# A change to a kernel

A Trainium2 kernel in raw Bass. Each change is traced through the code before it is run; then its result is given, and at the end why.

## The inputs

From the reference program:

~~~python
D_MODEL = 1024
BATCH = 1
SEQ = 512
DEPTH = 2
A_HEADS = 16
A_KV_HEADS = 4
A_HEAD_DIM = 64
A_REP = A_HEADS // A_KV_HEADS
IDX_HEADS = 8
IDX_DIM = 64
IDX_TOPK_MAX = 256
Q_BLOCK = 128
A_Q = A_HEADS * A_HEAD_DIM
A_KV = A_KV_HEADS * A_HEAD_DIM
A_IN = A_Q + 2 * A_KV + IDX_HEADS * IDX_DIM + IDX_DIM + IDX_HEADS
A_SPLITS = (A_Q, A_Q + A_KV, A_Q + 2 * A_KV, A_Q + 2 * A_KV + IDX_HEADS * IDX_DIM,
            A_Q + 2 * A_KV + IDX_HEADS * IDX_DIM + IDX_DIM)
B_HEADS = 4
B_DK = D_MODEL // 2 // B_HEADS
B_DV = D_MODEL // B_HEADS
B_GATE_RANK = 16
B_GATE_TAU = 16.0
B_CHUNK = 64
B_QK = B_HEADS * B_DK
B_V = B_HEADS * B_DV
B_IN = 2 * B_QK + 2 * B_V + B_GATE_RANK
B_SPLITS = (B_QK, 2 * B_QK, 2 * B_QK + B_V, 2 * B_QK + 2 * B_V)
D_FF = 4 * D_MODEL
ROPE_THETA = 500000.0
ROT_DIM = A_HEAD_DIM // 4
LN_EPS = 1e-5
RMS_EPS = 1e-6
DN_ALPHA = (2 * DEPTH) ** 0.25
DN_BETA = (8 * DEPTH) ** -0.25
N_A_LAYERS = (DEPTH + 1) // 2
N_B_LAYERS = DEPTH // 2
DEPTH_2 = 1
def setup_inputs(seed=0):
    out = dict(first_inputs(seed))
    for name, value in second_inputs(seed + 1).items():
        if name != "x":
            out[name + "_2"] = value
    return out
def setup_inputs(seed=0):
    import zlib
    import numpy as np
    out = dict(_drawn_inputs(seed))
    spreads = {}
    factors = {'b_b_a': 5.668,
     'b_g_norm': 8.0,
     'norm_mix_g_2': 8.0,
     'q_norm_g_2': 8.0,
     'k_norm_g_2': 8.0,
     'conv_b_2': 200.0,
     'mlstm_norm_g_2': 31.79,
     'norm_ffn_g_2': 11.503,
     'final_norm_g_2': 22.954}
    for name, (base, spread) in spreads.items():
        noise = np.random.default_rng([zlib.crc32(name.encode()), seed]).standard_normal(out[name].shape)
        drawn = base * np.exp(spread * noise) if base else spread * noise
        out[name] = jnp.asarray(drawn.astype(out[name].dtype))
    for name, factor in factors.items():
        out[name] = (out[name] * factor).astype(out[name].dtype)
    return out
~~~

## The kernel

This version passes the check below. Parts that the changes do not touch are left out, as marked.

~~~python
from contextlib import ExitStack
import numpy as np
import concourse.bass as bass
from concourse import mybir
F = mybir.dt.float32
R = mybir.dt.float32r
I32 = mybir.dt.int32
U8 = mybir.dt.uint8
ALU = mybir.AluOpType
ACT = mybir.ActivationFunctionType
AX = mybir.AxisListType.X
P = 128
T = 4
SEQ = 512
D = 1024
ALPHA = 4.0 ** 0.25
BIG = 1e30
NRAW = 3
NHL = 2
CH = 2048
# ... lines 21 to 23 left out
C_ID, C_CB, C_CBT, C_ONE, C_INV, C_RC, C_RS = 0, 128, 256, 384, 512, 520, 776
# ... lines 25 to 48 left out
        self.sem, self.n, self.value = sem, 0, {}
    def up(self, *names):
        self.n += 1
        for name in names:
            self.value[name] = self.n
        return self.sem, 1
    def at(self, name):
        return self.sem, self.value.get(name, 0)
    def now(self):
        return self.sem, self.n
# ... lines 59 to 63 left out
    def wait_ge(self, sem, value):
        if value > self.seen.get(sem.name, 0):
            self.seen[sem.name] = value
            self.engine.wait_ge(sem, value)
class Count:
    def wait_ge(self, sem, value):
        return self
    def then_inc(self, sem, by):
        return self
# ... lines 73 to 77 left out
class Banks:
    def __init__(self):
        self.of, self.read = {}, {}
        self.restart()
    def restart(self):
        self.order, self.user, self.before = list(range(8)), [None] * 8, {}
    def take(self, name, hold=False):
        b = self.order.pop(0)
        if not hold:
            self.order.append(b)
        self.before[name], self.user[b], self.of[name] = self.user[b], name, b
        return b
    def drop(self, name):
        self.order.append(self.of[name])
    def free(self, name, sem):
        return self.read.get(self.before[name], (sem, 0))
# ... lines 94 to 104 left out
    def take(self, prepare, look=1):
        i = self.used
        while i in self.ada_of:
            i += 1
        self.used = i + 1
        self.reach(prepare, look)
        return i
    def reach(self, prepare, look):
        ahead = self.used - 1
        for _ in range(look):
# ... lines 115 to 126 left out
    for _ in range(n):
        yield
def tick(jobs, n=1):
    for _ in range(n):
# ... lines 131 to 142 left out
def weight_plan(a_w_in, a_w_o, b_w_in, b_w_o, mlp_w_up, mlp_w_down, w_ada_2, w_in_2, w_out_2, w_gate_2, w_up_2, w_down_2):
    chunks, slot_of, ada_of, mixed = [], {}, {}, []
    turn = []
# ... lines 146 to 226 left out
def program(nc, x, positions, a_w_in, a_w_o, b_w_in, b_w_a2, b_b_a, b_g_norm, b_w_o, ln_mix_g, ln_mix_b,
# ... lines 228 to 231 left out
    with ctx:
        def sb(name, shape, dt=F):
            return ctx.enter_context(nc.sbuf_tensor(name, shape, dt))
        def sem(name):
            return ctx.enter_context(nc.semaphore(name))
# ... lines 237 to 239 left out
        raw = sb("raw", [P, NRAW, CH])
        wh = sb("wh", [P, NHL, CH], R)
        wl = sb("wl", [P, NHL, CH], R)
        with nc.sbuf_tensor("rz", [P, T, 1024], F) as rz:
# ... lines 244 to 248 left out
        C = sb("C", [P, C_END])
# ... lines 250 to 259 left out
        rot = sb("rot", [P, 2, T, 16])
# ... lines 261 to 272 left out
        with nc.sbuf_tensor("A", [P, 13344], F) as A:
# ... lines 274 to 279 left out
        bank = [ctx.enter_context(nc.psum_tensor(f"bank{i}", [P, 512], F)) for i in range(8)]
        s_gemm = Signal(sem("s_gemm"))
        s_turn = Signal(sem("s_turn"))
        s_mm = Signal(sem("s_mm"))
        s_high = Signal(sem("s_high"))
        s_xhigh = Signal(sem("s_xhigh"))
        s_act = Signal(sem("s_act"))
        s_low = Signal(sem("s_low"))
# ... lines 288 to 290 left out
        s_step = Signal(sem("s_step"))
        s_plow = Signal(sem("s_plow"))
        s_pool = Signal(sem("s_pool"))
# ... lines 294 to 299 stand in the diff
        G_WA2, G_M2, G_QK, G_FIN = 5, 9, 11, 12
        banks = Banks()
        chunks, slot_of, ada_of, mixed, core2 = weight_plan(a_w_in, a_w_o, b_w_in, b_w_o, mlp_w_up, mlp_w_down, w_ada_2, w_in_2, w_out_2,
                                            w_gate_2, w_up_2, w_down_2)
        slots = [(wh[:, 0], wl[:, 0]), (wh[:, 1], wl[:, 1]), (wh2, wl2), (wh3, wl3), (wal[:, 0], wal[:, 1])]
        last_in, slot_before = {}, {}
        for i, slot in slot_of.items():
# ... lines 307 to 313 stand in the diff
            return s_raw[i % NRAW], 16 * (i // NRAW + 1)
        def col(n, width):
            return small[:, n:n + width]
        ident = C[:, C_ID:C_ID + P]
# ... lines 318 to 353 left out
        qT = A[:, 0:4096].rearrange("p (j s) -> p j s", j=8)
# ... lines 355 to 358 left out
        bias = A[:, 7168:9216].rearrange("p (t n) -> p t n", t=T)
        tmp = A[:, 9216:11264].rearrange("p (t n) -> p t n", t=T)
# ... lines 361 to 367 left out
        PB1 = [rz[:, i // 2, 512 * (i % 2):512 * (i % 2) + 512] for i in range(8)]
        LAG = {"A": 3, "B": 2}
        PT1 = [kd, gb[:, :].rearrange("p (t n) -> p t n", t=T)]
# ... lines 371 to 416 left out
        def tensor_program(pe):
# ... lines 418 to 422 left out
            def parts(i):
                nk, ncol = chunks[i][1:3]
                H, L = (v[:, 0:nk * ncol].rearrange("p (k n) -> p k n", k=nk) for v in slots[slot_of[i]])
                return H, L, nk, ncol
            def turn(key, src, nt, ready):
                for j in range(nt):
                    b = banks.take((key, j))
                    w.wait_ge(*banks.free((key, j), s_act.sem))
                    w.wait_ge(*ready)
                    for t in range(T):
                        step = pe.transpose(bank[b][:, t * P:(t + 1) * P], src[:, t, j * P:(j + 1) * P], ident)
                    step.then_inc(*s_turn.up((key, j)))
            def gemm_tok(key, n, x_key, ticks=0, last_ticks=None, after=None, before=None, x_ready=None):
# ... lines 436 to 438 left out
                while k0 < 8:
# ... lines 440 to 443 left out
                    H, L, nk, ncol = parts(i)
                    assert ncol == n, (ncol, n)
# ... lines 446 to 457 stand in the diff
                            pe.matmul(o, X, L[:, k, :], start=False, stop=False)
                            step = pe.matmul(o, Y, H[:, k, :], start=False, stop=kk == 7)
                        names = [(key, t)] if k0 + nk == 8 else []
# ... lines 461 to 463 left out
                        if k0 + nk == 8:
# ... lines 465 to 468 left out
                    k0 += nk
            def gemm_T(key, x_key, ticks=0, at_end=None):
                i = cur.take(skip)
                H, L, nk, ncol = parts(i)
                assert nk == 8
                n = min(P, ncol)
                w.wait_ge(*low_of(i))
                for j in range(max(1, ncol // P)):
                    o = bank[banks.take((key, j))][0:n, :]
                    w.wait_ge(*banks.free((key, j), s_act.sem))
# ... lines 479 to 491 left out
            def panel_row(key, hi, lo, k0, ready, nk, first, i, t):
                for c in range(2):
                    H, L = parts(i[c])[0:2]
# ... lines 495 to 533 left out
            def turn_alone(key, t, src, ready):
                for q in range(2):
                    name = (key, "alone", t, q)
                    b = banks.take(name)
                    w.wait_ge(*banks.free(name, s_act.sem))
                    w.wait_ge(*ready)
                    for k in range(4 * q, 4 * q + 4):
                        step = pe.transpose(bank[b][:, (k % 4) * P:(k % 4) * P + P], src[:, k * P:(k + 1) * P], ident)
                    step.then_inc(*s_turn.up(name, *([(key, "row", t)] if q else [])))
            def cross(row_key, hi, lo, k0, k_ready, nk, first, x_key, groups, src, ready):
                i = [cur.take(skip, len(groups) + 1), cur.take(skip, 0)]
                def row(t):
                    panel_row(row_key, hi, lo, k0, k_ready, nk, first, i, t)
                def turned(t):
                    turn_row(x_key, t, src(t), ready(t))
                row(0)
                row(1)
                turned(0)
                row(2)
                turned(1)
                row(3)
                taken = [(key, cur.take(skip)) for key in groups]
                for p in range(2):
                    cols = slice(256 * p, 256 * p + 256)
                    for key, i in taken if p == 0 else taken[2:] + taken[:2]:
                        H, L, nk_, ncol = parts(i)
                        n, nj = min(P, ncol), max(1, ncol // P)
                        if p == 0:
                            w.wait_ge(*low_of(i))
                            for j in range(nj):
                                banks.take((key, j), True)
                                w.wait_ge(*banks.free((key, j), s_act.sem))
                        for k in range(8):
                            w.wait_ge(*s_xlow.at((x_key, p, k)))
                            for j in range(nj):
                                o = bank[banks.of[key, j]][0:n, cols]
                                c = slice(j * P, j * P + n)
                                pe.matmul(o, H[:, k, c], xh[:, k, cols], start=k == 0, stop=False)
                                pe.matmul(o, L[:, k, c], xh[:, k, cols], start=False, stop=False)
                                step = pe.matmul(o, H[:, k, c], xl[:, k, cols], start=False, stop=k == 7)
                                if p and k == 7:
                                    step.then_inc(*s_gemm.up((key, j), *([("chunk", i)] if j == nj - 1 else [])))
                            if p == 0 and k == 3 and key in groups[:2]:
                                turned(2 if key == groups[0] else 3)
                        if p:
                            for j in range(nj):
                                banks.drop((key, j))
            def first_half(key, hi, lo, ready, look=1):
# ... lines 582 to 584 left out
                for c in range(2):
                    i = cur.take(skip, look if c else 1)
                    H, L, nk, ncol = parts(i)
# ... lines 588 to 598 left out
            def first_by_pairs(key, x_key, src, ready):
                i = [cur.take(skip), cur.take(skip, 2)]
                for p in range(2):
                    for c in range(2):
                        H, L, nk, ncol = parts(i[c])
# ... lines 604 to 626 left out
            def down(key, n, nf, last=False, look=1):
# ... lines 628 to 630 left out
                else:
                    for c in range(2):
                        i = cur.take(skip, look if c else 1)
                        H, L, nk, ncol = parts(i)
# ... lines 635 to 653 left out
            def attend(key, bufs, PTs, qv, kv_, vv_, nheads, grp, causal, q_ready):
                N = nheads * T // 2
# ... lines 656 to 672 left out
                def turn_p(i):
                    n = width(i // 2 % T)
                    b = banks.take((key, "p", i))
                    w.wait_ge(*banks.free((key, "p", i), s_act.sem))
                    w.wait_ge(*(s_pool if by_pool(key, i) else s_step).at((key, "norm", i)))
                    for kb in range(n // P):
                        step = pe.transpose(bank[b][:, kb * P:(kb + 1) * P], bufs[i % NB][:, kb * P:(kb + 1) * P], ident)
                    step.then_inc(*s_turn.up((key, "p", i)))
                def outs(j, g):
                    if g == 0:
                        banks.take((key, "o", j), True)
                        w.wait_ge(*banks.free((key, "o", j), s_act.sem))
# ... lines 685 to 689 left out
                    for kb in range(last + 1):
                        c = slice(max(kb, 2 * g) * P if causal else 2 * g * P, (2 * g + 2) * P)
                        for p in range(2):
                            step = pe.matmul(o[64 * p:64 * p + 64, c], vv_(kb, (2 * j + p) // grp), PTs[p][:, kb, c],
                                             start=kb == 0, stop=kb == last)
                    step.then_inc(*s_mm.up((key, "o", j, g)))
# ... lines 696 to 715 stand in the diff
            gemm_T("ik", "x")
            b = banks.take("ikT")
            w.wait_ge(*banks.free("ikT", s_act.sem))
            w.wait_ge(*s_act.at(("ik", 0)))
            for t in range(T):
                step = pe.transpose(bank[b][:, t * 72:(t + 1) * 72], ikf[:, t * P:(t + 1) * P], ident[0:72, 0:72])
            step.then_inc(*s_turn.up("ikT"))
            turn("iqT", tmp, 4, s_step.at("rot iq"))
            turn("ikT2", kd1, 1, s_step.at("rot ik"))
            for t in range(1, T):
                n = P * (t + 1)
                for hh in range(8):
                    half = slice(64 * (hh % 2), 64 * (hh % 2) + 64)
                    b = banks.take(("index", t, hh))
                    w.wait_ge(*banks.free(("index", t, hh), s_act.sem))
# ... lines 731 to 734 left out
            def later(key, src, ready):
                yield from idle(3)
                turn(key, src, 4, ready)
            gemm_tok("kv", 512, "x", 3)
            jobs.append(later("kT", kd, s_pool.at("rot k")))
            gemm_tok(("q", 0), 512, "x", 2)
            jobs.append(later(("qT", 0), tmp, s_pool.at("rot q")))
            gemm_tok(("q", 1), 512, "x", 2)
            drain(jobs)
            def a_ready(hd):
# ... lines 745 to 751 stand in the diff
                return lambda t: s_act.at((x_key, "row", t))
            first_half("o1", xh, xl, lambda k: s_xlow.at(("A", "o", k)), 3)
            cross("o1", xh, xl, 4, lambda k: s_xlow.at(("A", "o", k)), 4, False, "x1", [("m1", "up", 0, 0), ("m1", "up", 0, 1)], rows, normed("x1"))
            mlp("m1", "x1", 3)
            cross(("m1", "down", 7), uh[:, 1], ul[:, 1], 0, lambda f: s_xlow.at(("m1", "u", 7)), 4, True, "x2", [("qk", 0), ("qk", 1), "al"], rows, normed("x2"))
            for q in range(4):
                b = banks.take(("zz", q))
                w.wait_ge(*banks.free(("zz", q), s_act.sem))
# ... lines 760 to 764 left out
            def levels():
                for i in range(len(UNITS) + 4):
                    if 0 <= i - 3 < len(UNITS):
# ... lines 768 to 770 left out
                        w.wait_ge(*banks.free(("lv", i - 3), s_act.sem))
# ... lines 772 to 857 left out
            for t in range(T):
# ... lines 859 to 862 left out
                for k in range(8):
                    H, L = parts(i[k // 4])[0:2]
# ... lines 865 to 922 left out
            def gate_products():
                W = [parts(i) for i in Wo]
                for t in range(T):
                    b = banks.take(("og", t), True)
                    w.wait_ge(*banks.free(("og", t), s_act.sem))
                    for k in range(8):
                        H, L = W[k // 4][0:2]
# ... lines 930 to 939 left out
            def memory():
# ... lines 941 to 950 left out
                for m, (hh, d) in enumerate(MEM):
# ... lines 952 to 963 left out
                    for tt in range(2):
# ... lines 965 to 970 left out
                        for t in (2 * tt, 2 * tt + 1):
                            src = list(range(0, t + 1) if d == 0 else range(t, T))
# ... lines 973 to 996 left out
            for t in range(T):
                for j in range(4):
# ... lines 999 to 1002 left out
                    if t == T - 1:
                        step.then_inc(*s_turn.up(("ymT", j)))
# ... lines 1005 to 1019 left out
        def scalar_program(act):
            w = Waits(act)
            cur = Cursor(chunks, ada_of, core2)
            jobs = []
            def high(i):
# ... lines 1025 to 1030 stand in the diff
                if lent.get(i) == "o1":
                    w.wait_ge(*s_mm.at(("A", "o", 7, 1)))
                elif lent.get(i) == "o2":
                    w.wait_ge(*s_turn.at(("y", "row", T - 1)))
                elif lent.get(i) == "o3":
                    w.wait_ge(*s_turn.at(("ymT", 3)))
                act.activation(slots[slot_of[i]][0][:, 0:n], raw[:, i % NRAW, 0:n], ACT.Copy).then_inc(*s_high.up(i))
            def turned_to(key, nt, dst):
                for j in range(nt):
                    w.wait_ge(*s_turn.at((key, j)))
                    act.activation(dst[:, j, :], bank[banks.of[key, j]][:, :], ACT.Copy).then_inc(*s_act.up((key, j)))
                    banks.read[key, j] = s_act.at((key, j))
            def gemm_tok(key, n, evict, ticks=0, last_ticks=None, first=None):
                k0 = 0
                while k0 < 8:
# ... lines 1046 to 1048 left out
                    nk = chunks[cur.take(high)][1]
# ... lines 1050 to 1101 left out
            def cross(x_key, gain, shift, n_groups):
                cur.take(high, n_groups + 1)
                cur.take(high, 0)
                def row(t):
                    w.wait_ge(*s_row.at((x_key, "mrs", t)))
                    act.activation(h[:, t, :], h[:, t, :], ACT.Identity, bias=mrs[:, t:t + 1],
                                   scale=ln_rs[:, t:t + 1]).then_inc(*s_act.up((x_key, "row", t)))
                row(0)
                row(1)
                row(2)
                half(x_key, 0, gain, shift)
                row(3)
                half(x_key, 1, gain, shift)
                for _ in range(n_groups):
                    cur.take(high)
# ... lines 1117 to 1133 left out
            def mlp(key, look):
                def evict(j, ps, n, q):
# ... lines 1136 to 1141 left out
                    if n > 1:
                        w.wait_ge(*s_gemm.at((key, "u read", n - 2)))
                    act.activation(uh[:, n % 2, i, :], rb[:, i, :], ACT.Copy).then_inc(*s_xhigh.up((key, "u", n, i)))
# ... lines 1145 to 1152 left out
                cur.owed.clear()
            def attend(key, bufs, PTs, nheads, causal, emit, pt1_ready):
                N = nheads * T // 2
# ... lines 1156 to 1162 stand in the diff
                            hd = 2 * j + i % 2
                            pb = bufs[i % NB][:, 0:P * (t + 1) if causal else SEQ]
                            w.wait_ge(*s_step.at((key, "max", i)))
                            act.activation(pb, pb, ACT.Exp, bias=nmx[:, hd, t:t + 1], scale=-1.0,
                                           accum_out=sm[:, hd, t:t + 1]).then_inc(*s_act.up((key, "exp", i)))
                    g = u - lag
                    if 0 <= g < N:
                        j, t = g // T, g % T
                        n = P * (t + 1) if causal else SEQ
                        w.wait_ge(*s_turn.at((key, "p", 2 * g)))
                        if j:
                            w.wait_ge(*s_mm.at((key, "o", j - 1, t // 2)))
# ... lines 1175 to 1181 stand in the diff
                        emit(j, bank[banks.of[key, "o", j]][:, :])
                    yield
            for t in range(T):
                for q in range(2):
                    name = ("x", "alone", t, q)
                    w.wait_ge(*s_turn.at(name))
                    act.activation(xh[:, 4 * q:4 * q + 4, t * P:(t + 1) * P], bank[banks.of.get(name, 0)][:, :].rearrange("p (k s) -> p k s", k=4),
                                   ACT.Copy).then_inc(*s_xhigh.up(("x", t, q)))
# ... lines 1190 to 1199 left out
            w.wait_ge(*s_turn.at("ikT"))
            for q in range(2):
                act.activation(kd1[:, :, q * 64:(q + 1) * 64], pi[:, :, 0:64], ACT.Copy).then_inc(*s_act.up())
# ... lines 1203 to 1232 left out
            def emit_a(j, ps):
# ... lines 1234 to 1290 left out
            def chunks_of_gla():
# ... lines 1292 to 1295 left out
                for c in range(4):
                    for f in range(2):
# ... lines 1298 to 1302 left out
                        for q in (2 * f, 2 * f + 1):
                            o = bank[banks.of["go", c, f]][:, (q % 2) * 256:(q % 2) * 256 + 256]
                            dst = gv[:, c, q * 256:(q + 1) * 256]
# ... lines 1306 to 1444 left out
            def memory():
# ... lines 1446 to 1452 left out
                for m, (hh, d) in enumerate(MEM):
                    for s in range(T):
                        yield
                        o0, o1 = ((s + 1) * P, SEQ) if d == 0 else (0, s * P)
# ... lines 1457 to 1515 left out
            for n in range(len(FG) + 1):
                if n < len(FG):
                    for q in range(FG[n][1] // 2):
# ... lines 1519 to 1523 left out
                        def evict_up(j, ps):
# ... lines 1525 to 1529 left out
                            act.activation(uh[:, n % 2, 2 * q + j, :], ub[:, 2 * (nu % 4) + j, :], ACT.Copy).then_inc(*s_xhigh.up(("m3", "u", nu, j)))
# ... lines 1531 to 1545 left out
        def vector_program(dve):
            w = Waits(dve)
            cur = Cursor(chunks, ada_of, core2)
            jobs = []
# ... lines 1550 to 1556 stand in the diff
                    if kt == 0:
                        w.wait_ge(*(s_mm.at(("ada", r - 1)) if r else s_mm.at(("A", "o", 7, 1))))
                        if r == 2:
                            w.wait_ge(*s_turn.at(("y", "row", T - 1)))
                        w.wait_ge(*s_step.at("cond"))
                        step = dve.tensor_scalar(acc, rw, cond[:, 0:1], None, ALU.mult)
                    else:
                        w.wait_ge(*s_low.at(("ada", r, kt - 1)))
                        step = dve.scalar_tensor_tensor(acc, rw, cond[:, kt:kt + 1], acc, ALU.mult, ALU.add)
                    step.then_inc(*s_low.up(i, ("ada", r, kt), ("ada", r)))
# ... lines 1567 to 1572 stand in the diff
                k0 = 0
                while k0 < 8:
                    if k0 and last_ticks is not None:
                        drain(jobs)
                        ticks = last_ticks
                    nk = chunks[cur.take(low)][1]
                    for t in range(T):
                        if k0 + nk == 8 and evict:
                            evict(t)
                        tick(jobs, ticks)
                    k0 += nk
            def gemm_T(key, evict=None, ticks=0, at_end=None):
                ncol = chunks[cur.take(low)][2]
# ... lines 1586 to 1629 left out
            def cross(row_key, x_key, n_groups, evict):
                cur.take(low, n_groups + 1)
                cur.take(low, 0)
                def column(t, c):
                    row_column(row_key, t, c, evict)
                def scale(t):
                    row_scale(x_key, t)
                    w.wait_ge(*s_row.now())
                    dve.scalar_tensor_tensor(mrs[:, t:t + 1], mv[:, t, 0:1], -1.0, ln_rs[:, t:t + 1], ALU.mult,
                                             ALU.mult).then_inc(*s_row.up((x_key, "mrs", t)))
                for t in range(T - 1):
                    column(t, 0)
                    column(t, 1)
                    scale(t)
                for k in range(4):
                    split(x_key, 0, k)
                column(T - 1, 0)
                split(x_key, 0, 4)
                split(x_key, 0, 5)
                column(T - 1, 1)
                split(x_key, 0, 6)
                split(x_key, 0, 7)
                scale(T - 1)
                for k in range(8):
                    split(x_key, 1, k)
                for _ in range(n_groups):
                    cur.take(low)
# ... lines 1657 to 1696 left out
            def residual(h_ready):
                def evict(t, c, ps, name):
                    hv = h[:, t, c * 512:(c + 1) * 512]
                    w.wait_ge(*h_ready(t))
                    dve.scalar_tensor_tensor(hv, hv, ALPHA, ps, ALU.mult, ALU.add).then_inc(*s_row.up(name))
                    banks.read[name] = s_row.at(name)
                return evict
# ... lines 1704 to 1751 left out
            def rotary(name, view, nh):
                ta = gb[:, 0:nh * 16 * T].rearrange("p (t g k) -> p t g k", t=T, k=16)
                tb = gb[:, 512:512 + nh * 16 * T].rearrange("p (t g k) -> p t g k", t=T, k=16)
                cv = cosd.unsqueeze(2).broadcast_to([P, T, nh, 16])
                sv = sind.unsqueeze(2).broadcast_to([P, T, nh, 16])
                dve.tensor_tensor(ta, view[:, :, :, 0:16], cv, ALU.mult).then_inc(*s_step.up())
                dve.tensor_tensor(tb[:, :, :, 0:8], view[:, :, :, 8:16], sv[:, :, :, 0:8], ALU.mult).then_inc(*s_step.up())
                dve.tensor_tensor(tb[:, :, :, 8:16], view[:, :, :, 0:8], sv[:, :, :, 8:16], ALU.mult).then_inc(*s_step.up())
                w.wait_ge(*s_step.now())
                dve.tensor_tensor(view[:, :, :, 0:16], ta, tb, ALU.add).then_inc(*s_step.up(name))
            def attend(key, bufs, PTs, nheads, causal, emit, pt1_ready):
                N = nheads * T // 2
                NB = len(bufs)
# ... lines 1765 to 1771 stand in the diff
                        for i in (2 * u, 2 * u + 1):
                            hd = 2 * j + i % 2
# ... lines 1774 to 1776 left out
                            if i >= NB:
                                w.wait_ge(*s_turn.at((key, "p", i - NB)))
                            if causal:
                                w.wait_ge(*s_step.at(("bias", t)))
                                dve.tensor_tensor_reduce(pb, bank[b][:, 0:n], bias[:, t, 0:n], -0.125, 3e38, ALU.add, ALU.min,
# ... lines 1782 to 1798 left out
                    g = u - lag
                    if 0 <= g < N:
# ... lines 1801 to 1803 left out
                        w.wait_ge(*s_turn.at((key, "p", i)))
# ... lines 1805 to 1808 left out
                                w.wait_ge(*r)
                        dve.tensor_copy(PTs[1][:, 0:n // P, t * P:(t + 1) * P],
# ... lines 1811 to 1817 stand in the diff
                        emit(j, bank[banks.of[key, "o", j]][:, :])
                        banks.read[key, "o", j] = s_xlow.at((key, "o", j))
                    yield
            for t in range(T):
                for q in range(2):
                    name, c = ("x", "alone", t, q), slice(t * P, (t + 1) * P)
                    w.wait_ge(*s_xhigh.at(("x", t, q)))
                    dve.tensor_tensor(xl[:, 4 * q:4 * q + 4, c], bank[banks.of.get(name, 0)][:, :].rearrange("p (k s) -> p k s", k=4),
                                      xh[:, 4 * q:4 * q + 4, c].bitcast(F), ALU.subtract).then_inc(
                                          *s_xlow.up(("x", t, q), *([("x", k) for k in range(4 * q, 4 * q + 4)] if t == T - 1 else [])))
                    banks.read[name] = s_xlow.at(("x", t, q))
                if t in (0, 3):
                    cur.make(low)
# ... lines 1831 to 1854 left out
            dve.tensor_scalar(sind[:, :, 0:8], sind[:, :, 8:16], -1.0, None, ALU.mult).then_inc(*s_step.up("rot"))
# ... lines 1856 to 1869 left out
            for t in range(1, T):
                n = P * (t + 1)
                s_ = bias[:, t, 0:n]
                for hh in range(8):
                    r, w_ = rel[n_rel % 4], iw[:, t, hh:hh + 1]
# ... lines 1875 to 1877 left out
                    else:
                        w.wait_ge(*s_step.now())
                        dve.scalar_tensor_tensor(s_, r[:, 0:n], w_, s_, ALU.mult, ALU.add).then_inc(*s_step.up(("index", n_rel)))
# ... lines 1881 to 1884 left out
            dve.tensor_copy(bias[:, 0, 0:P], CB).then_inc(*s_step.up(("bias", 0)))
            def top_k():
                for t in range(1, T):
                    n = P * (t + 1)
                    s_, w_ = bias[:, t, 0:n], picked[:, 0:n]
                    src = s_
                    w.wait_ge(*s_step.at(("scored", t)))
                    for r in range(16):
                        if r:
                            w.wait_ge(*s_step.at(("replaced", t, r - 1)))
                        dve.max(m8[:, :], src).then_inc(*s_step.up())
                        w.wait_ge(*s_step.now())
                        dve.match_replace(w_, m8[:, :], src, -3e38).then_inc(*s_step.up(("replaced", t, r)))
# ... lines 1898 to 1917 stand in the diff
            mlp("m1", "x1", 2, 3)
            cross(("m1", "down", 7), "x2", 3, add_down("m1", 7))
            for q in range(4):
                w.wait_ge(*s_mm.at(("zz", q)))
                dve.tensor_scalar(zz[:, q, :], bank[banks.of["zz", q]][:, :], BA[:, q:q + 1], None, ALU.add).then_inc(*s_step.up(("zz", q)))
                banks.read["zz", q] = s_step.at(("zz", q))
            cur.take(low)
# ... lines 1925 to 1931 left out
            dve.scalar_tensor_tensor(zz, zz, 0.0, z2, ALU.min, ALU.subtract).then_inc(*s_step.up())
# ... lines 1933 to 1942 left out
            def levels():
                for i in range(len(UNITS) + 4):
                    g = i - 2
                    if 0 <= g < len(UNITS) and UNITS[g][1] < 7:
# ... lines 1947 to 1949 left out
                        w_, q4, k4 = blk(wb[g % 4], s), blk(gq[:, :, cs], s), blk(gk_[:, :, cs], s)
# ... lines 1951 to 2201 left out
            def memory():
# ... lines 2203 to 2217 left out
                for m, (hh, d) in enumerate(MEM):
                    for s in range(T):
                        yield
                        c0 = s * P if d == 0 else 0
                        o0, o1 = ((s + 1) * P, SEQ) if d == 0 else (0, s * P)
# ... lines 2223 to 2384 left out
        def gpsimd_program(pool):
            w = Waits(pool)
            def rotary(name, view, nh):
                ta = gb[:, 0:nh * 16 * T].rearrange("p (t g k) -> p t g k", t=T, k=16)
                tb = gb[:, 512:512 + nh * 16 * T].rearrange("p (t g k) -> p t g k", t=T, k=16)
                cv = cosd.unsqueeze(2).broadcast_to([P, T, nh, 16])
                sv = sind.unsqueeze(2).broadcast_to([P, T, nh, 16])
                pool.tensor_tensor(ta, view[:, :, :, 0:16], cv, ALU.mult).then_inc(*s_pool.up())
                pool.tensor_tensor(tb[:, :, :, 0:8], view[:, :, :, 8:16], sv[:, :, :, 0:8], ALU.mult).then_inc(*s_pool.up())
                pool.tensor_tensor(tb[:, :, :, 8:16], view[:, :, :, 0:8], sv[:, :, :, 8:16], ALU.mult).then_inc(*s_pool.up())
                w.wait_ge(*s_pool.now())
                pool.tensor_tensor(view[:, :, :, 0:16], ta, tb, ALU.add).then_inc(*s_pool.up(name))
            def attend(key, bufs, nheads, causal):
                NB = len(bufs)
                rc = att[:, 2, 0:nheads, :]
                for i in range(nheads * T):
                    if not by_pool(key, i):
                        continue
                    hd, t = 2 * (i // (2 * T)) + i % 2, i // 2 % T
                    pb = bufs[i % NB][:, 0:P * (t + 1) if causal else SEQ]
                    w.wait_ge(*s_step.at((key, "rc", i)))
                    pool.tensor_scalar(pb, pb, rc[:, hd, t:t + 1], None, ALU.mult).then_inc(*s_pool.up((key, "norm", i)))
# ... lines 2407 to 2409 left out
            def low(i):
                n = chunks[i][1] * chunks[i][2]
                H, L = slots[slot_of[i]]
# ... lines 2413 to 2419 stand in the diff
            rotary("rot k", kd.rearrange("p t (g k) -> p t g k", k=64), 8)
            low(6)
            low(7)
            w.wait_ge(*s_act.at((("q", 0), T - 1)))
# ... lines 2424 to 2429 stand in the diff
            w.wait_ge(*s_row.at(("x1", "h", T - 1)))
            load_two(ln_mlp_g[0], ln_mlp_b[0])
            w.wait_ge(*s_gemm.at((("m1", "down", 7), T - 1, 1)))
            pool.dma_start(wa2, b_w_a2[0]).then_inc(s_gb, 16)
            for i, (c, n) in enumerate(UNITS):
# ... lines 2435 to 2437 left out
                cs = slice(c * P, (c + 1) * P)
                bv = bb[:, :, cs].rearrange("p h (n two s) -> p h n two s", two=2, s=s)
                ref = bv[:, :, :, 0, s - 1:s].broadcast_to([P, 4, 64 // s, s])
                w_ = wb[i % 4].rearrange("p h (n two s) -> p h n two s", two=2, s=s)
# ... lines 2442 to 2444 left out
                pool.tensor_tensor(w_[:, :, :, 1, :], bv[:, :, :, 1, :], ref, ALU.subtract).then_inc(*s_pool.up())
                pool.tensor_tensor(w_[:, :, :, 0, :], ref, bv[:, :, :, 0, :], ALU.subtract).then_inc(*s_pool.up(("lv", i)))
# ... lines 2447 to 2455 left out
            attend("B", PB2, 8, False)
            w.wait_ge(*s_step.at(("ym", T - 1)))
            pool.dma_start(fg, final_norm_g_2.partition_broadcast(P)).then_inc(s_gb, 16)
        def sync_program(sp):
            w = Waits(sp)
# ... lines 2461 to 2466 stand in the diff
                sp.dma_start(h[:, t, :], x[0, t * P:(t + 1) * P, :]).then_inc(s_h[t], 16)
                if t == 0:
                    fetch(0)
            fetch(1)
            for dst, src in small_loads:
                sp.dma_start(dst, src).then_inc(s_in, 16)
            fetch(2)
            for i in range(NRAW, core2):
                w.wait_ge(*low_of(i - NRAW))
                fetch(i)
            w.wait_ge(*s_mm.at("middle"))
            for i in range(core2, len(chunks)):
                w.wait_ge(*low_of(i - NRAW))
                fetch(i)
            for t in range(T):
                w.wait_ge(*s_row.at(("out", t)))
                sp.dma_start(out[0, t * P:(t + 1) * P, :], facc[:, t, :]).then_inc(s_out, 16)
            sp.wait_ge(s_out, 16 * T)
# ... lines 2485 to 2492 left out
        def _(e):
            tensor_program(e)
        @block.scalar
        def _(e):
            scalar_program(e)
        @block.vector
        def _(e):
            vector_program(e)
        @block.gpsimd
        def _(e):
            gpsimd_program(e)
        @block.sync
        def _(e):
# ... lines 2506 to 2534 left out
~~~

## The check

Each version is built for the chip and then run in the instruction-level simulator with its race detector on. The run must end, and the outputs must be finite and agree with the reference within bounds. A version can fail by a data race, a semaphore race, a deadlock, NaN or inf, wrong values, a read of memory that it has not written, or a refusal by the build. The simulator fills memory that was never written with NaN and refuses most reads of bytes that still belong to an earlier tile.

## Change 1, to the kernel above

~~~diff
--- before.py
+++ after.py
@@ -294,6 +294,7 @@
         s_raw = [sem(f"s_raw{i}") for i in range(NRAW)]
         s_h = [sem(f"s_h{t}") for t in range(T)]
         s_in = sem("s_in")
+        s_first = sem("s_first")
         s_gb = sem("s_gb")
         s_out = sem("s_out")
         signals = [s_gemm, s_turn, s_mm, s_high, s_xhigh, s_act, s_low, s_xlow, s_xhalf, s_row, s_step, s_plow, s_pool]
@@ -307,7 +308,7 @@
             slot_before[i] = last_in.get(slot)
             last_in[slot] = i
         lent = {i: key for i0, key in zip(mixed, ("o1", "o2", "o3")) for i in (i0 + 2, i0 + 3)}
-        pool_low = (4, 5, 6, 7, 8)
+        pool_low = (5, 6, 7, 8)
         def low_of(i):
             return (s_plow if i in pool_low else s_low).at(i)
         def landed(i):
@@ -446,12 +447,14 @@
                     for t in range(T):
                         if before and k0 == 0:
                             before(t)
-                        w.wait_ge(*low_of(i))
+                        w.wait_ge(*(low_of(i) if i else s_low.at("first")))
                         o = bank[banks.of[key, t]][:, 0:n]
                         if k0 == 0:
                             w.wait_ge(*banks.free((key, t), s_act.sem))
                         for k in range(nk):
                             kk = k0 + k
+                            if k == nk // 2:
+                                w.wait_ge(*low_of(i))
                             w.wait_ge(*s_xlow.at(x_ready(t, kk) if x_ready else (x_key, kk)))
                             X, Y = xh[:, kk, t * P:(t + 1) * P], xl[:, kk, t * P:(t + 1) * P]
                             pe.matmul(o, X, H[:, k, :], start=kk == 0, stop=False)
@@ -696,20 +699,32 @@
                     if g:
                         banks.drop((key, "o", j))
                 lag = LAG[key]
-                for u in range(N + lag + 2):
+                for u in range(N + lag + 3):
                     if u < N:
                         scores(u)
                     g = u - lag
                     if 0 <= g < N:
                         turn_p(2 * g)
                         turn_p(2 * g + 1)
-                    g = u - lag - 1
+                    g = u - lag - 2
                     if 0 <= g < N and g % 2:
                         outs(g // T, g % T // 2)
                     yield
+            def warm(n):
+                b = banks.take(("warm", n))
+                w.wait_ge(*banks.free(("warm", n), s_act.sem))
+                w.wait_ge(s_h[0], 16)
+                for _ in range(n):
+                    step = pe.transpose(bank[b][:, 0:P], ident, ident)
+                step.then_inc(*s_turn.up(("warm", n)))
+                banks.read["warm", n] = s_turn.at(("warm", n))
             def x_turned(t):
+                if t == 0:
+                    warm(14)
                 for u in ((0, 1), (2,), (3,), ())[t]:
                     turn_alone("x", u, h[:, u], (s_h[u], 16 if u else 32))
+                    if u == 0:
+                        warm(26)
             for i in range(2):
                 cur.make(skip)
             gemm_tok("iq", 512, "x", before=x_turned, x_ready=lambda t, k: ("x", t, k // 4))
@@ -745,7 +760,7 @@
                 return [s_act.at((("qT", hd // 8), 3)), s_act.at(("kT", 3)), s_act.at(("kv", T - 1))]
             for n, _ in enumerate(attend("A", PB1, PT1, qT, kT, lambda kb, g: vt[:, kb, g * 64:g * 64 + 64], 16, 4, True, a_ready)):
                 if n == 3:
-                    turn(("qT", 1), tmp, 4, s_step.at("rot q1"))
+                    turn(("qT", 1), tmp, 4, s_pool.at("rot q1"))
             def rows(t):
                 return h[:, t]
             def normed(x_key):
@@ -1025,6 +1040,12 @@
                 if i in ada_of:
                     return
                 n = chunks[i][1] * chunks[i][2]
+                if i == 0:
+                    w.wait_ge(s_first, 16)
+                    act.activation(wh[:, 0, 0:n // 2], raw[:, 0, 0:n // 2], ACT.Copy).then_inc(*s_high.up("first"))
+                    w.wait_ge(*landed(i))
+                    act.activation(wh[:, 0, n // 2:n], raw[:, 0, n // 2:n], ACT.Copy).then_inc(*s_high.up(i))
+                    return
                 w.wait_ge(*landed(i))
                 if slot_before[i] is not None:
                     w.wait_ge(*s_gemm.at(("chunk", slot_before[i])))
@@ -1156,7 +1177,7 @@
                 NB = len(bufs)
                 nmx, sm = att[:, 0, 0:nheads, :], att[:, 1, 0:nheads, :]
                 lag = LAG[key]
-                for u in range(N + lag + 2):
+                for u in range(N + lag + 3):
                     if u < N:
                         j, t = u // T, u % T
                         for i in (2 * u, 2 * u + 1):
@@ -1175,7 +1196,7 @@
                         copy_to((key, "pt", 2 * g), PTs[0][:, 0:n // P, t * P:(t + 1) * P],
                                 bank[banks.of[key, "p", 2 * g]][:, 0:n].rearrange("p (k q) -> p k q", q=P))
                         banks.read[key, "p", 2 * g] = s_act.at((key, "pt", 2 * g))
-                    g = u - lag - 1
+                    g = u - lag - 2
                     if 0 <= g < N and g % T == T - 1:
                         j = g // T
                         w.wait_ge(*s_mm.at((key, "o", j, 1)))
@@ -1550,7 +1571,10 @@
             def low(i):
                 if i in pool_low:
                     return
-                w.wait_ge(*landed(i))
+                if i == 0:
+                    w.wait_ge(s_first, 16)
+                else:
+                    w.wait_ge(*landed(i))
                 if i in ada_of:
                     r, kt = ada_of[i] // 8, ada_of[i] % 8
                     rw = raw[:, i % NRAW, :]
@@ -1567,6 +1591,14 @@
                     return
                 n = chunks[i][1] * chunks[i][2]
                 H, L = slots[slot_of[i]]
+                if i == 0:
+                    c = slice(0, n // 2)
+                    w.wait_ge(*s_high.at("first"))
+                    dve.tensor_tensor(L[:, c], raw[:, 0, c], H[:, c].bitcast(F), ALU.subtract).then_inc(*s_low.up("first"))
+                    c = slice(n // 2, n)
+                    w.wait_ge(*s_high.at(i))
+                    dve.tensor_tensor(L[:, c], raw[:, 0, c], H[:, c].bitcast(F), ALU.subtract).then_inc(*s_low.up(i))
+                    return
                 w.wait_ge(*s_high.at(i))
                 dve.tensor_tensor(L[:, 0:n], raw[:, i % NRAW, 0:n], H[:, 0:n].bitcast(F), ALU.subtract).then_inc(*s_low.up(i))
             def gemm_tok(key, evict=None, ticks=0, last_ticks=None):
@@ -1765,7 +1797,7 @@
                 w.wait_ge(*s_step.now())
                 nmx, sm, rc = (att[:, q, 0:nheads, :] for q in range(3))
                 lag = LAG[key]
-                for u in range(N + lag + 2):
+                for u in range(N + lag + 3):
                     if u < N:
                         j, t = u // T, u % T
                         n = P * (t + 1) if causal else SEQ
@@ -1811,7 +1843,7 @@
                                         bank[banks.of[key, "p", i]][:, 0:n].rearrange("p (k q) -> p k q", q=P)).then_inc(
                                             *s_step.up((key, "pt", i)))
                         banks.read[key, "p", i] = s_step.at((key, "pt", i))
-                    g = u - lag - 1
+                    g = u - lag - 2
                     if 0 <= g < N and g % T == T - 1:
                         j = g // T
                         w.wait_ge(*s_xhigh.at((key, "o", j)))
@@ -1898,20 +1930,15 @@
                         src = w_
                         yield
                     w.wait_ge(*s_step.at(("replaced", t, 15)))
-                    dve.tensor_tensor(s_, w_, s_, ALU.is_equal).then_inc(*s_step.up())
-                    w.wait_ge(*s_step.now())
-                    dve.tensor_scalar(s_, s_, -BIG, None, ALU.mult).then_inc(*s_step.up(("bias", t)))
+                    dve.tensor_scalar(s_, w_, -1e38, -BIG, ALU.is_gt, ALU.mult).then_inc(*s_step.up(("bias", t)))
             jobs.append(top_k())
             gemm_tok("kv", None, 3)
             gemm_tok(("q", 0), None, 2)
             gemm_tok(("q", 1), None, 2)
-            w.wait_ge(*s_act.at((("q", 1), T - 1)))
-            w.wait_ge(*s_pool.at("rot q"))
-            rotary("rot q1", tmp.rearrange("p t (g k) -> p t g k", k=64), 8)
             drain(jobs)
             def emit_a(j, ps):
                 dve.tensor_tensor(xl[:, j, :], ps, xh[:, j, :].bitcast(F), ALU.subtract).then_inc(*s_xlow.up(("A", "o", j)))
-            for _ in attend("A", PB1, PT1, 16, True, emit_a, ()):
+            for _ in attend("A", PB1, PT1, 16, True, emit_a, [s_pool.at("rot q1")]):
                 pass
             first_half(3)
             cross("o1", "x1", 2, residual(lambda t: (s_h[t], 16 if t else 32)))
@@ -2413,7 +2440,6 @@
                 w.wait_ge(*landed(i))
                 w.wait_ge(*s_high.at(i))
                 pool.tensor_tensor(L[:, 0:n], raw[:, i % NRAW, 0:n], H[:, 0:n].bitcast(F), ALU.subtract).then_inc(*s_plow.up(i))
-            low(4)
             low(5)
             w.wait_ge(*s_act.at(("kv", T - 1)))
             w.wait_ge(*s_step.at("rot ik"))
@@ -2424,6 +2450,9 @@
             w.wait_ge(*s_pool.at("rot k"))
             rotary("rot q", tmp.rearrange("p t (g k) -> p t g k", k=64), 8)
             low(8)
+            w.wait_ge(*s_act.at((("q", 1), T - 1)))
+            w.wait_ge(*s_pool.at("rot q"))
+            rotary("rot q1", tmp.rearrange("p t (g k) -> p t g k", k=64), 8)
             attend("A", PB1, 16, True)
             w.wait_ge(*s_mm.at(("A", "o", 7, 1)))
             load_two(ln_mix_g[0], ln_mix_b[0])
@@ -2461,6 +2490,10 @@
             def fetch(i):
                 src, nk, ncol = chunks[i]
                 dst = raw[:, i % NRAW, 0:nk * ncol].rearrange("p (k n) -> p k n", k=nk)
+                if i == 0:
+                    sp.dma_start(dst[:, 0:nk // 2], src[:, 0:nk // 2]).then_inc(s_first, 16)
+                    sp.dma_start(dst[:, nk // 2:], src[:, nk // 2:]).then_inc(s_raw[0], 16)
+                    return
                 sp.dma_start(dst, src).then_inc(s_raw[i % NRAW], 16)
             sp.dma_start(ident, cst[:, C_ID:C_ID + P]).then_inc(s_h[0], 16)
             for t in range(T):
~~~

### Trace

1. Hunks in order.
- New semaphore `s_first`.
- `pool_low` loses 4, so `low_of(4)` moves from `s_plow` to `s_low`.
- PE `gemm_tok`: chunk 0 first waits on `s_low.at("first")`, and `low_of(i)` is waited at `k == nk // 2`.
- PE `attend`: one more trip, `outs` at `g = u - lag - 2`. New `warm(n)`: takes a bank, transposes `ident`, raises `s_turn`. Called in `x_turned(0)`.
- PE `turn(("qT", 1), ...)` waits on `s_pool.at("rot q1")`.
- ACT `high(0)` split into halves of `wh[:, 0]`.
- ACT `attend`: loop length and `emit` shifted.
- DVE `low(0)`: waits `s_first`, split into halves of `L`.
- DVE `attend`: loop length and `emit` shifted.
- DVE `top_k`: two instructions fused. DVE `rotary("rot q1")` and its two waits removed. `pt1_ready` becomes `[s_pool.at("rot q1")]`.
- Pool: `low(4)` removed, `rotary("rot q1")` added on `tmp` and `gb`.
- SP `fetch(0)` split into two DMAs on `s_first` and `s_raw[0]`.

2. Split of chunk 0. `s_first` gets one DMA, so 16 means the first half has landed. `s_raw[0]` still gets one increment of 16 per fetch, so `landed(0)` = 16 and `landed(3)` = 32 are unchanged. With `n = 512` and `CH = 2048`, nk is at most 4. For nk = 4, `dst[:, 0:2]` is columns 0:1024, which equals `0:n // 2`. ACT waits `s_first`, writes `wh[:, 0, 0:1024]`, then waits `landed(0)` for the rest. This assumes `slot_of[0]` is 0, which `weight_plan` decides in lines left out. DVE's second half reads `raw[:, 0, 1024:2048]` after `s_high.at(0)`, which follows `landed(0)`, so it is ordered through ACT. PE k = 0, 1 need only "first", and k = 2 waits `low_of(0)`. The refill `fetch(3)` waits `low_of(0)` = 2 on `s_low`, after both halves and, through `s_high`, after both ACT reads. The halves line up.

3. `low(4)` on DVE. `low` returns early only for `i in pool_low`, so DVE now does chunk 4 when its cursor reaches it. SP's `fetch(7)` and PE both use `low_of(4)`, which names `s_low`. The pool's `low(5)` keeps its own `landed` and `s_high` waits. Nothing is dropped.

4. `warm`. `ident` and `h[:, 0]` both raise `s_h[0]` by 16. The passing code waits 32 for row 0 (`16 if u else 32`) and uses 32 again in `residual(lambda t: (s_h[t], 16 if t else 32))`. The new line is `w.wait_ge(s_h[0], 16)`, followed by transposes that read `ident`. Question: does 16 mean that `ident` has landed? SP issues `sp.dma_start(ident, ...).then_inc(s_h[0], 16)` and, with no wait between, `sp.dma_start(h[:, 0, :], ...).then_inc(s_h[0], 16)`. Both are in flight together on one semaphore. The Trainium skill, "DMA: Bandwidth & Descriptors", states that completion is not FIFO per issuing engine. It also states that two DMAs in flight on one semaphore can fill a count with the later one's increments. So 16 can be met by the `x` load alone, or by a mix of the two. Was 32 already waited for? `warm(14)` runs in `before(0)`, ahead of `turn_alone("x", 0, ...)`, and `x_turned(0)` is the first PE work printed after `cur.make(skip)`. `seen` holds nothing for `s_h0`, so the wait is emitted at 16. The wait can be met by different increments, and it comes at the very start of PE's stream. The read of `ident` behind it is then unordered with its DMA, but the wait comes first.

5. `warm(26)` follows the wait at 32, so its wait at 16 is filtered by `value > self.seen.get(...)`. The banks are taken unheld and rotate. The next user of a warm bank waits `banks.read["warm", n]` on `s_turn`. The shape [128, 128] fp32 into PSUM matches the other transposes. Names on `s_turn` are looked up by key, so the waits follow the two extra increments. Whether the four "iq" banks are held is decided in lines left out.

6. Rotary moved to Pool. It reads and writes `tmp` after `s_act.at((("q", 1), T - 1))`, the same waits DVE had. Scratch is `gb[:, 0:512]` and `gb[:, 512:1024]` (nh·16·T = 512). The earlier Pool rotary is finished through `s_pool.at("rot q")`. Operands are all SBUF, which is legal for GpSimd. `gb` is also `PT1[1]`, written by DVE's `tensor_copy(PTs[1]...)`. That write is now guarded by `pt1_ready = [s_pool.at("rot q1")]` through `w.wait_ge(*r)`, whose condition is left out. PE's `turn` waits on the new semaphore. Is there a cycle? Pool waits only on ACT's q1 eviction and on `low(8)`, both ahead of attention, and DVE reaches its PT1 copy at u = 3 at the earliest. The removed DVE wait on `s_pool.at("rot q")` is covered, since "rot q1" comes later on the same semaphore.

7. Fused `top_k`. `picked` holds -3e38 at selected positions. The old code gave -BIG where `w_ == s_` (unselected) and -0 where replaced. The new code gives `w_ > -1e38` times -BIG. Unselected scores and masked entries of -1e30 exceed -1e38 and get -BIG, while selected ones get -0. For t = 1, n = 256, 16 rounds of 8 pick 128. The result is the same provided the mask constant in `CB` is above -1e38, and its value is left out. The wait on ("replaced", t, 15) still precedes the write of `s_`.

8. Later `outs`. Layer A has lag 3 and N = 32. `outs(0, 0)` (g = 1) moves to u = 6 and `outs(0, 1)` (g = 3) to u = 8. The last one, g = 31, is at u = 36, inside `range(38)`. ACT's copy for g = 4 (j = 1, t = 0) is at u = 7 and waits `s_mm.at((key, "o", 0, 0))`, issued at u = 6. For g = 6 (t = 2, u = 9) it waits ("o", 0, 1), issued at u = 8. For g = 5 at u = 8 it waits ("o", 0, 0). `outs(0, 1)` reads columns 256:512 only, while the copies for t = 0, 1 write columns 0:256, so they do not overlap. `outs(1, 0)` takes its bank at u = 10 after the drop at u = 8, and `emit` for j = 0 is at u = 8 on ACT and DVE. No cycle shows in the printed lines.

9. Forecast. Steps 2, 3 and 5 to 8 close on printed lines. The open fault is in step 4: `w.wait_ge(s_h[0], 16)` in `warm(14)` sits at half the count of a semaphore fed by two unordered DMAs, where the passing code waits 32. It is met at the start of the run on every schedule. The wait precedes the unordered read of `ident`, so a semaphore race is expected first, with a data race on `C` as the second reading.

Verdict before the run: it fails with a semaphore race (chance of passing: 10 in 100).

### Result

The version failed with a semaphore race.

~~~text
SemaphoreRace: PE (I-53) waits for semaphore $116 s_h0 >= 16, which can be met by SP (I-16397) (incremented it to 16) and also by SP (I-16398) (incremented it to 32): on hardware the wait may pass after either.
~~~

## Trying a fix

Step 4 found it: PE's I-53 is the `s_h[0], 16` wait in `warm`; SP's I-16397 and I-16398 are the `ident` and row-0 loads, both counted on `s_h0`. `ident` needs its own semaphore; the 32s in `x_turned` and `residual` become 16. Delaying row 0 would waste the overlap.

~~~diff
--- before.py
+++ after.py
@@ -296,4 +296,5 @@
         s_in = sem("s_in")
         s_first = sem("s_first")
+        s_ident = sem("s_ident")
         s_gb = sem("s_gb")
         s_out = sem("s_out")
@@ -714,5 +715,5 @@
                 b = banks.take(("warm", n))
                 w.wait_ge(*banks.free(("warm", n), s_act.sem))
-                w.wait_ge(s_h[0], 16)
+                w.wait_ge(s_ident, 16)
                 for _ in range(n):
                     step = pe.transpose(bank[b][:, 0:P], ident, ident)
@@ -723,5 +724,5 @@
                     warm(14)
                 for u in ((0, 1), (2,), (3,), ())[t]:
-                    turn_alone("x", u, h[:, u], (s_h[u], 16 if u else 32))
+                    turn_alone("x", u, h[:, u], (s_h[u], 16))
                     if u == 0:
                         warm(26)
@@ -1942,5 +1943,5 @@
                 pass
             first_half(3)
-            cross("o1", "x1", 2, residual(lambda t: (s_h[t], 16 if t else 32)))
+            cross("o1", "x1", 2, residual(lambda t: (s_h[t], 16)))
             mlp("m1", "x1", 2, 3)
             cross(("m1", "down", 7), "x2", 3, add_down("m1", 7))
@@ -2496,5 +2497,5 @@
                     return
                 sp.dma_start(dst, src).then_inc(s_raw[i % NRAW], 16)
-            sp.dma_start(ident, cst[:, C_ID:C_ID + P]).then_inc(s_h[0], 16)
+            sp.dma_start(ident, cst[:, C_ID:C_ID + P]).then_inc(s_ident, 16)
             for t in range(T):
                 sp.dma_start(h[:, t, :], x[0, t * P:(t + 1) * P, :]).then_inc(s_h[t], 16)
~~~

Each of `s_ident` and `s_h[0]` now has one DMA, so 16 has one meaning on each. PE passes the `s_ident` wait in `warm(14)` before every later transpose, so `ident` stays ordered for row 0. The main risk is a left-out line that still waits for 32 on `s_h[0]`, which would deadlock; a fault hidden behind the first one, in the moved rotary or the later `outs`, is the smaller risk. Chance of passing: 79 in 100.

The patched version passed the check.

The run confirms that the semaphore race is gone and that no left-out wait for 32 on `s_h[0]` stops the run, the main risk that the forecast named; the patched version was not run on a chip. The patch cures the fault: each of the two loads now has its own count. It costs one semaphore, and `warm(14)` still need not wait for row 0. The other hunks were run only together, so the pass does not test any one of them alone.

## Why change 1 failed

The rule comes from the Trainium skill, "DMA: Bandwidth & Descriptors": HWDGE completion is not FIFO per issuing engine, and with two DMAs in flight on one semaphore a partial count can be filled by the later one. Before the change, both printed waits on `s_h[0]` asked for the full 32.

On a chip the wait could pass before `ident` lands (not run). The early transposes fill a bank with data that no printed line reads, and `turn_alone` still waited 32, so harm to outputs is not shown.

The trace in hindsight. The forecast was right, and step 4 decided it. One sentence of step 9 is false: steps 2 and 5 to 8 do not all close on printed lines, as listed below.

The second reading, an unordered read of `ident`, goes with the same fault: in the patched version `warm` waits for `s_ident`, which only that load raises in the printed lines.

Several steps rested on left-out lines: step 2 (`slot_of[0]` is 0, nk = 4), step 5 (whether the "iq" banks are held), step 6 (the condition on `pt1_ready`), step 7 (the `CB` value) and step 8 (no cycle). The patched version keeps those hunks but for the semaphore counts and passes, which settles these doubts for the simulator only.

To carry over. When a change adds a wait on a DMA semaphore, or a DMA that raises one, count the DMAs that can be in flight on it together. If the later of two is ordered neither after the wait nor after the increments that the wait counts, only their full sum says that a given one has landed.
